# A change to a kernel

A Trainium2 kernel in Tile. Each change is traced through the code before it is run; then its result is given, and at the end why.

## The inputs

From the reference program:

~~~python
D_MODEL = 1024
BATCH = 1
SEQ = 256
DEPTH = 2
N_META = 16
CHUNK = 128
PAD = CHUNK
ROPE_THETA = 10000.0
EPS = 1e-6
LB_FLOOR = 1e-30
RET_HEADS = 4
RET_DK = 128
RET_DV = 256
HG_HEADS = 8
HG_DK = 128
HG_DV = 128
DA_HEADS = 8
DA_DH = 64
DA_DV = 2 * DA_DH
N_BRANCH = 3
BRANCH_WIDTH = 1024
D_FF = 2816
CONV_W = 3
Q_BLOCK = 128
MASK_VALUE = -1e30
RET_QK_W = RET_HEADS * RET_DK
RET_V_W = RET_HEADS * RET_DV
HG_K_W = HG_HEADS * HG_DK
HG_V_W = HG_HEADS * HG_DV
DA_QK_W = DA_HEADS * 2 * DA_DH
DA_V_W = DA_HEADS * DA_DV
IN_SPLITS = (RET_QK_W, RET_QK_W, RET_V_W, RET_V_W, HG_K_W, HG_K_W, HG_V_W, HG_V_W, DA_QK_W, DA_QK_W, DA_V_W, N_BRANCH * D_MODEL)
IN_WIDTH = sum(IN_SPLITS)
F32 = jnp.float32
kernel_name = 'hybrid_retention_hgrn2_diffattn_block'
_drawn_inputs = setup_inputs
def setup_inputs(seed: int = 0) -> dict:
    key = jax.random.key(seed)
    ks = jax.random.split(key, 16)
    def nrm(k, shape, scale):
        return jax.random.normal(k, shape, F32) * scale
    return {
        'x': nrm(ks[0], (BATCH, SEQ, D_MODEL), 1.0),
        'meta': nrm(ks[1], (N_META, D_MODEL), 1.0),
        'norm_mix_g': 1.0 + nrm(ks[2], (DEPTH, D_MODEL), 0.02),
        'w_in': nrm(ks[3], (DEPTH, D_MODEL, IN_WIDTH), D_MODEL ** -0.5),
        'w_branch': nrm(ks[4], (DEPTH, N_BRANCH, BRANCH_WIDTH, D_MODEL), BRANCH_WIDTH ** -0.5),
        'w_out': nrm(ks[5], (DEPTH, D_MODEL, D_MODEL), D_MODEL ** -0.5),
        'hg_lb': nrm(ks[6], (DEPTH, HG_K_W), 0.1),
        'da_lambda': nrm(ks[7], (DEPTH, 4, DA_DH), 0.1),
        'da_subln_g': 1.0 + nrm(ks[8], (DEPTH, DA_DV), 0.02),
        'norm_ffn_g': 1.0 + nrm(ks[9], (DEPTH, D_MODEL), 0.02),
        'w_ffn_in': nrm(ks[10], (DEPTH, D_MODEL, 2 * D_FF), D_MODEL ** -0.5),
        'ffn_conv_w': nrm(ks[11], (DEPTH, CONV_W, 2 * D_FF), CONV_W ** -0.5),
        'ffn_conv_b': nrm(ks[12], (DEPTH, 2 * D_FF), 0.01),
        'w_ffn_out': nrm(ks[13], (DEPTH, D_FF, D_MODEL), D_FF ** -0.5),
        'norm_final_g': 1.0 + nrm(ks[14], (D_MODEL,), 0.02),
    }
def setup_inputs(seed=0):
    import zlib
    import numpy as np
    out = dict(_drawn_inputs(seed))
    spreads = {}
    factors = {'da_subln_g': 4.753,
     'norm_ffn_g': 2.723,
     'ffn_conv_b': 5.683,
     'norm_final_g': 8.311,
     'hg_lb': 8.0}
    for name, (base, spread) in spreads.items():
        noise = np.random.default_rng([zlib.crc32(name.encode()), seed]).standard_normal(out[name].shape)
        drawn = base * np.exp(spread * noise) if base else spread * noise
        out[name] = __import__('jax').numpy.asarray(drawn.astype(out[name].dtype))
    for name, factor in factors.items():
        out[name] = (out[name] * factor).astype(out[name].dtype)
    return out
~~~

## The kernel

This version passes the check below. Parts that the changes do not touch are left out, as marked.

~~~python
import bisect
import heapq
import math
from contextlib import ExitStack
import numpy as np
import concourse.bass as bass
import concourse.tile as tile
from concourse import mybir
from concourse.bass_isa import ReduceOp
F32 = mybir.dt.float32
F32R = mybir.dt.float32r
U8 = mybir.dt.uint8
AF = mybir.ActivationFunctionType
ALU = mybir.AluOpType
PSUM = bass.MemoryType.PSUM
ADD, SUB, MUL = ALU.add, ALU.subtract, ALU.mult
P = 128
DEPTH = 2
META = 16
SEQ = 256
T = META + SEQ
D = 1024
KD = D // P
FF = 2816
FK = FF // P
EPS = 1e-6
THETA = 10000.0
RET_HEADS, RET_DK = 4, 128
DA_DH = 64
MASKED = -1e30
LEVELS = (64, 32, 16, 8, 4, 2, 1)
TAIL = T - 2 * P
BANK = 512
CHUNK_TILES = 8
SLOTS = 14
LEAD = 6.0
MARGIN = 12.0
EARLY = 12.0
DEFER = 4
WARM = 11
MARKS = "+!*"
LATE = 3
HOLD, PULL = 3.0, 8.0
BACK = 0.09
SURE = 0.3
BASE = {"rq": 0, "rk": 4, "rv": 8, "rg": 16, "hq": 24, "hf": 32, "hi": 40, "hg": 48,
        "dq": 56, "dk": 64, "dv": 72, "m0": 80, "m1": 88, "m2": 96}
def _pairs(name, lo, hi):
    return [(name, j) for j in range(lo, hi)]
ORDER = (
    _pairs("hq", 0, 2) + _pairs("hf", 0, 4) + _pairs("hg", 0, 4) + _pairs("hi", 0, 2)
    + [("+hga", 0), ("!hga", 0), ("+hgoa", 0)]
    + _pairs("hq", 2, 4)
    + [("+hgb", 0)]
    + _pairs("rg", 0, 4) + _pairs("rq", 0, 2) + _pairs("rk", 0, 2) + _pairs("hi", 2, 4)
    + _pairs("rv", 0, 4)
    + [("!hgoa", 0), ("+ret", 0)]
    + _pairs("dq", 0, 2) + _pairs("m0", 0, 4)
    + [("!hgb", 0)]
    + _pairs("dv", 0, 2)
    + [("+hgob", 0)]
    + _pairs("dk", 0, 2)
    + [("+daa", 0), ("*b0", 0), ("!ret", 0), ("!hgob", 0)]
    + _pairs("dq", 2, 4) + _pairs("b0", 0, 4) + _pairs("dk", 2, 4) + _pairs("dv", 2, 4)
    + [("+dab", 0)]
    + _pairs("m1", 0, 4)
    + [("*b1", 0)]
    + _pairs("b1", 0, 4)
    + [("*b2", 0), ("!da", 0)]
    + _pairs("m2", 0, 4) + _pairs("b2", 0, 4) + _pairs("wo", 0, 4) + _pairs("fi", 0, 22)
    + _pairs("fo", 0, 4)
)
def _ktiles(name):
    return FK if name == "fo" else KD
def _ks(name):
    ks = list(range(_ktiles(name)))
    if name in BASE or name == "fi":
        return ks
    blocks = [ks[i : i + 4][::-1] for i in range(0, len(ks), 4)]
    if name == "wo":
        blocks[-1] = [5, 4, 7, 6]
    return sum(blocks, [])
def _turns(li):
# ... lines 84 to 87 left out
    if li == 0:
        groups[:2] = [pairs[:2]]
    turned = [[x] for n in (BASE, ("fi",)) for x in [x for x in pairs if x[0] in n][DEFER - 1 : DEFER]]
    out = []
    for group in groups:
        if group == [("fo", 3)]:
            out.append([("fo", 3, k, f) for f in range(2) for k in _ks("fo")])
        else:
# ... lines 96 to 98 left out
            out[-1] += [x + (k, f) for x in group for k in ks[nk // 2 :] for f in range(2)]
            if group in turned:
                out[-1] = out[-1][nk:] + out[-1][:nk]
    if li == DEPTH - 1:
        out.append([("fo", j, k, f) for k in range(FK) for j in range(KD // 2) for f in range(2)])
    return out
STREAM = sum(2 * _ktiles(n) for n, _ in ORDER if n[0] not in MARKS)
LINE = 256
BEGIN = 64
BLOCK = 64
WIDE = 320
ROOM = CHUNK_TILES * P + LINE // 4
T0 = META - 2
FULL = ("rk", "rv", "hf", "hi", "dk", "dv")
APART = (64, 160)
def _places(depth=DEPTH):
# ... lines 115 to 127 left out
    for c in range(0, len(wants), CHUNK_TILES):
        mine = wants[c : c + CHUNK_TILES]
        order, places = list(range(CHUNK_TILES)), [[0] * CHUNK_TILES for _ in range(2)]
        if c // CHUNK_TILES > 1 and None not in mine:
            order.sort(key=lambda i: mine[i][0] % LINE)
        for part in range(2):
            at = 0
# ... lines 135 to 142 left out
def _boxes(*places):
    def box(first, n):
        for inner in (n, 2, 1):
# ... lines 146 to 148 left out
            for at in places:
                at = at[first : first + n]
                one = at[1] - at[0] if inner > 1 else P
                two = at[inner] - at[0] if inner < n else 0
                if one < 1 or two < 0 or any(at[i] != at[0] + i // inner * two + i % inner * one for i in range(n)):
                    break
                dims.append((at[0], two, one))
            if len(dims) == len(places):
                return first, n // inner, inner, dims
# ... lines 158 to 164 left out
def _rope_perm(d):
    out = []
    for q in range(d // 32):
        out += list(range(16 * q, 16 * q + 16))
        out += list(range(d // 2 + 16 * q, d // 2 + 16 * q + 16))
    return np.array(out)
def _columns(name, tile_):
    c = np.arange(tile_ * P, (tile_ + 1) * P)
    if name in ("rq", "rk"):
        return c[_rope_perm(128)]
    if name in ("dq", "dk"):
        p = _rope_perm(64)
        return c[np.concatenate([p, 64 + p])]
    return c
# ... lines 179 to 199 left out
def _rope_tables(d, reps):
    f = np.float32
    inv = f(THETA) ** (-np.arange(0, d, 2, dtype=f) / f(d))
    ang = np.arange(T, dtype=f)[None, :] * inv[:, None].astype(f)
    cos, sin = np.cos(ang).astype(f), np.sin(ang).astype(f)
    perm = _rope_perm(d)
    c = np.concatenate([cos, cos])[perm]
    s = np.concatenate([-sin, sin])[perm]
    return np.tile(c, (reps, 1)), np.tile(s, (reps, 1))
C_COS_R, C_SIN_R, C_COS_D, C_SIN_D, C_MASK, C_IDENT, C_OWN, C_DECT, C_FIRST, C_SUM, C_MAP, C_END = \
    np.cumsum([0, T, T, T, T, T, P, P, P, 4 * META, 4 * META, 2]).tolist()
def _constants():
# ... lines 212 to 219 left out
    def decay(keys, queries):
        gap = (queries[None, :] - keys[:, None]).astype(f)
        d = np.exp(lg[None, :, None] * np.maximum(gap, 0)[:, None, :]) * f(RET_DK ** -0.5)
        return np.where(gap[:, None, :] >= 0, d, 0).astype(f)
# ... lines 224 to 234 left out
    def level(s, keys, queries):
        q, key = np.arange(queries)[None, :], np.arange(keys)[:, None]
        return ((key // (2 * s) == q // s) & (key % (2 * s) < s)).astype(f)
    def odd(keys, queries):
        return (np.arange(keys)[:, None] == 2 * np.arange(queries)[None, :] + 1).astype(f)
    def even(keys, queries):
        return (np.arange(keys)[:, None] == np.arange(queries)[None, :] // 2 * 2).astype(f)
    lev = np.zeros((P, 2 * 64 + 192), f)
    block = [level(s, 32, 16) for s in LEVELS[2:6]] + [odd(32, 16), even(32, 32)]
    lev[:, :112] = np.tile(np.concatenate(block, axis=1), (4, 1))
# ... lines 245 to 247 left out
S_GM, S_GF, S_LB, S_SUB, S_CW, S_CB, S_LAM, S_END = np.cumsum(
    [0, DEPTH * KD, DEPTH * KD, DEPTH * 8, DEPTH, DEPTH * 3 * 2 * FK, DEPTH * 2 * FK,
     DEPTH * 4 * DA_DH]).tolist()
def _small(norm_mix_g, norm_ffn_g, hg_lb, da_subln_g, ffn_conv_w, ffn_conv_b,
           da_lambda):
    def feat(a):
        a = a.reshape(-1, a.shape[-1] // P, P)
        return a.transpose(2, 0, 1).reshape(P, -1)
    parts = [feat(norm_mix_g), feat(norm_ffn_g), feat(hg_lb), feat(da_subln_g),
             feat(ffn_conv_w), feat(ffn_conv_b),
             np.broadcast_to(da_lambda.reshape(1, -1), (P, da_lambda.size))]
    return np.ascontiguousarray(np.concatenate(parts, axis=1))
def _layout(x, meta, norm_mix_g, w_in, w_branch, w_out, hg_lb, da_lambda, da_subln_g,
            norm_ffn_g, w_ffn_in, ffn_conv_w, ffn_conv_b, w_ffn_out, norm_final_g):
    h = np.concatenate([meta, x[0]], axis=0).T.reshape(KD, P, T).transpose(1, 0, 2)
    c, dec, lev = _constants()
    return {
        "h": np.ascontiguousarray(h).reshape(P, KD * T),
        "w": _stream(w_in, w_branch, w_out, w_ffn_in, w_ffn_out),
        "small": _small(norm_mix_g, norm_ffn_g, hg_lb, da_subln_g, ffn_conv_w,
                        ffn_conv_b, da_lambda),
        "const": c, "dec": dec, "lev": lev,
        "gl": np.ascontiguousarray(np.broadcast_to(norm_final_g.reshape(1, D), (P, D))),
    }
class _Op:
    __slots__ = ("engine", "run", "cost", "key", "func", "tiles", "need", "after", "ready", "fed")
    def __init__(self, engine, run, cost, key, func):
        self.engine, self.run, self.cost, self.key, self.func = engine, run, cost, key, func
        self.tiles, self.need, self.after, self.ready, self.fed = set(), 0, [], 0.0, 0.0
class _Plan:
    CROSS = 0.4
    FREE = 0.5
    SWITCH = 1.3
    SETS = {AF.Exp: "le", AF.Ln: "le", AF.Silu: "silu", AF.Sigmoid: "sigmoid"}
    def __init__(self, tc):
        self.tc, self.nc = tc, tc.nc
        self.ops, self.seen, self.tag, self.room = [], {}, {}, {}
        self.key = 0.0
        self.group = None
        self.psum = set()
        self.main = []
    def tile(self, pool, shape, dtype, tag, bufs, name):
        t = pool.tile(shape, dtype, tag=tag, name=name, bufs=bufs)
        n = t.tensor.name
        self.seen[n] = []
        if tag in ("main", "bank", "acc"):
            self.psum.add(n)
        self.tag[n] = tag
        self.room[tag] = bufs
        return t
    def _span(self, ap):
        step = ap.ap[0][0]
        lo = ap.offset % step
        hi = lo + 1 + sum((n - 1) * abs(s) for s, n in ap.ap[1:])
        if ap.tensor.name in self.psum:
            lo, hi = lo // BANK * BANK, -(-hi // BANK) * BANK
        return ap.tensor.name, lo, hi
    def add(self, engine, run, cost, outs, ins, func=None):
        op = _Op(engine, run, cost, self.key, func)
        deps = set()
        for aps, write in ((ins, False), (outs, True)):
            for ap in aps:
                n, lo, hi = self._span(ap)
# ... lines 311 to 330 left out
    def hold(self, *tiles):
        for t in tiles:
            self.ops[-1].tiles.add(t.tensor.name)
    def queue(self, first, last):
        first.need += 1
        last.after.append(first)
    def in_turn(self, ops):
        taken, last = {}, {}
        for op in ops:
            for n in sorted(op.tiles):
                tag = self.tag[n]
                if n in taken:
                    self.queue(op, taken[n])
                    continue
                taken[n] = op
                if last.get(tag, op) is not op:
                    self.queue(op, last[tag])
                last[tag] = op
    def spread(self, ops, a, b):
        total = sum(o.cost + 0.25 for o in ops)
        at = 0.0
        for o in ops:
            o.key = a + (b - a) * at / total
            at += o.cost + 0.25
# ... lines 355 to 372 left out
        def push(op):
            nonlocal count
            count += 1
            heapq.heappush(later[op.engine], (op.ready, count, op))
# ... lines 377 to 379 left out
        def start(op, t):
            want = {}
            for n in op.tiles:
                if n not in held:
                    want[self.tag[n]] = want.get(self.tag[n], 0) + 1
            for tag, k in want.items():
                if len(free[tag]) < k:
                    return None
                t = max(t, sorted(free[tag])[k - 1])
            return t
        def rank(op, t):
            if op.engine == "pe" and op not in mains:
                return op.key - PULL if beside and op.fed + SURE <= t else op.key + HOLD
            late = 8.0 if op.func in self.SETS and self.SETS[op.func] != tables else 0.0
            return op.key + late
# ... lines 395 to 456 left out
    def issue(self):
        order = [None] + self.order()
        with self.tc.manual_schedule():
            for op in order:
                if op is None:
                    self.nc.scalar.preload_act_table_set("natural_log_exp_and_others")
                else:
                    op.run()
class _Engine:
    def __init__(self, plan, engine, name, fixed, each):
        self.plan, self.engine, self.name, self.fixed, self.each = plan, engine, name, fixed, each
    def __getattr__(self, method):
        f = getattr(self.engine, method)
        def call(*args, **kw):
# ... lines 471 to 491 left out
            elif method == "dma_start":
                cost = self.fixed + self.each * n * outs[0].shape[0]
            self.plan.add(self.name, lambda: f(*args, **kw), cost, outs, ins, args[2] if method == "activation" else None)
        return call
class _Weights:
    def __init__(self, plan, pool, w, act, dve, sp):
        self.plan, self.pool, self.w = plan, pool, w
        self.act, self.dve, self.sp = act, dve, sp
        self.used = 0
        self.places = _places()
    def part(self, t, at, two, one, outer, inner):
        return bass.AP(t.tensor, t.offset + at, [list(t.ap[0]), [max(two, 1), outer], [one, inner], [1, P]])
    def next(self):
        c, i = divmod(self.used, CHUNK_TILES)
        self.used += 1
        if i == 0:
            due = self.plan.key
            room = [P, ROOM]
            raw = self.plan.tile(self.pool, [P, CHUNK_TILES * P], F32, "wraw", 3, f"wraw{c}")
            hi = self.plan.tile(self.pool, room, F32R, "whi", 4, f"whi{c}")
            lo = self.plan.tile(self.pool, room, F32R, "wlo", 4, f"wlo{c}")
            self.plan.key = due - LEAD
            pieces = 1 if c > 1 else 2
            for p in range(pieces):
# ... lines 516 to 520 left out
                for first, outer, inner, dims in _boxes(*mine):
                    src = self.part(raw, (p * n + first) * P, inner * P, P, outer, inner)
                    to_hi, to_lo = (self.part(t, *x, outer, inner) for t, x in zip((hi, lo), dims))
                    self.act.activation(to_hi, src, AF.Copy)
                    self.dve.tensor_tensor(out=to_lo, in0=src, in1=to_hi.bitcast(F32), op=SUB)
            self.plan.key = due
            self.cut = hi, lo
        return tuple(t[:, at[i] : at[i] + P] for t, at in zip(self.cut, self.places[c][1]))
    def chunk(self):
        for _ in range(CHUNK_TILES):
            self.next()
        return self.cut
def build(tc, a, depth=DEPTH, probe=None):
    with ExitStack() as ctx:
        plan = _Plan(tc)
        _trace(ctx, tc, plan, a, depth, probe or {})
        plan.issue()
    return plan
def _trace(ctx, tc, plan, a, depth, probe):
# ... lines 540 to 543 left out
    pool = _Engine(plan, nc.gpsimd, "pool", 0.04, 0.85e-3)
    sync = _Engine(plan, nc.sync, "sp", 0.06, 4 / 360e3)
    act_queue = _Engine(plan, nc.scalar, "act", 0.06, 0.0)
    cp = ctx.enter_context(tc.tile_pool(name="cp", bufs=1))
    wp = ctx.enter_context(tc.tile_pool(name="wp", bufs=3))
    sp = ctx.enter_context(tc.tile_pool(name="sp", bufs=SLOTS))
    gp = ctx.enter_context(tc.tile_pool(name="gp", bufs=3))
    tp = ctx.enter_context(tc.tile_pool(name="tp", bufs=2))
    mp = ctx.enter_context(tc.tile_pool(name="mp", bufs=2, space=PSUM))
    bp = ctx.enter_context(tc.tile_pool(name="bp", bufs=2, space=PSUM))
    weights = _Weights(plan, wp, a["w"], act, dve, sync)
    serial = [0]
    def new(pool_, shape, dt, tag, bufs, name):
        serial[0] += 1
        return plan.tile(pool_, shape, dt, tag, bufs, f"{name}_{serial[0]}")
    def fixed(shape, name, dt=F32):
        return new(cp, shape, dt, name, 1, name)
    def slot(name, dt=F32):
        return new(sp, [P, 4 * T], dt, "slot", SLOTS, name)
    def slot4(name, dt=F32):
        return slot(name, dt).rearrange("p (a t) -> p a t", a=4)
    def gate_tile(name):
        return new(gp, [P, KD, T], F32, "gate", 3, name)
    def temp(cols, tag, bufs=2):
        return new(tp, [P, cols], F32, tag, bufs, tag)
    def temp2(tag, bufs=2):
        return temp(2 * T, tag, bufs).rearrange("p (a t) -> p a t", a=2)
    def bank(name):
        return new(bp, [P, 512], F32, "bank", 2, name)
    def acc_bank(name):
        return new(bp, [P, 512], F32, "acc", 2, name)
    def tt(out, x, y, op):
        dve.tensor_tensor(out=out, in0=x, in1=y, op=op)
    def stt(out, x, s, y, op0, op1):
        dve.scalar_tensor_tensor(out=out, in0=x, scalar=s, in1=y, op0=op0, op1=op1)
    def ts(out, x, s1, s2, op0, op1=ALU.bypass):
        dve.tensor_scalar(out=out, in0=x, scalar1=s1, scalar2=s2, op0=op0, op1=op1)
    def pair(t, n=2):
        return t.unsqueeze(1).to_broadcast([t.shape[0], n, t.shape[1]])
    def note(name, t):
        if name in probe:
            sync.dma_start(probe[name], t)
    small = fixed([P, S_END], "small")
    fixed([P, KD], "pad")
    plan.key = -10.0
    sync.dma_start(small[:, :S_LB], a["small"][:, :S_LB])
    h = fixed([P, KD, T], "h")
    for k in range(0, KD, 2):
        plan.key = -9.0 if k == 0 else 1.4 * k - 7.0
        sync.dma_start(h[:, k : k + 2, :].rearrange("p a t -> p (a t)"), a["h"][:, k * T : (k + 2) * T])
    plan.key = 7.0 + EARLY
    sync.dma_start(small[:, S_LB:], a["small"][:, S_LB:])
    plan.key = 12.0 + EARLY
    const = fixed([P, C_END], "const")
    sync.dma_start(const, a["const"])
    ident = const[:, C_IDENT : C_IDENT + P]
    masks = fixed([P, 5 * 64], "masks", U8)
    lev = masks[:, : 2 * 64]
    inner = masks[:64, 2 * 64 :]
    lev_f = slot("levf")[:, : 5 * 64]
    sync.dma_start(lev_f, a["lev"])
    plan.key = 18.0 + EARLY
    dve.tensor_copy(masks, lev_f)
    plan.key = -5.0
    def ones(value, name):
        t = fixed([P, P], name)
        pool.memset(t, value)
        return t
    ones_d = ones(1.0 / D, "ones_d")
    plan.key = -9.5
    warm = bank("warm")
    for _ in range(WARM):
        pe.matmul(warm[:, :P], ones_d, ones_d, start=True, stop=True)
    plan.key = -5.0
    eps = fixed([P, 1], "eps")
# ... lines 619 to 622 left out
    def x_tile(k, folded):
        return tuple(t[:, k % 4, :] for t in xs[1 if k >= 4 else 2 if folded else 0])
# ... lines 625 to 627 left out
    def lambda_init(li):
        return 0.8 - 0.6 * math.exp(-0.3 * li)
    def parameters():
# ... lines 631 to 643 left out
        ts(floor, lbp, 1e-30, None, ALU.max)
        lp = small[:, S_LAM:S_END].rearrange("p (m two d) -> p m two d", two=2, d=DA_DH)
        pr = temp(2 * T, "two_c", 1)[:, : 2 * DEPTH * DA_DH].rearrange("p (m d) -> p m d", d=DA_DH)
        sl = temp(8, "p8")[:, : 2 * DEPTH]
        tt(pr, lp[:, :, 0, :], lp[:, :, 1, :], MUL)
        dve.tensor_reduce(out=sl, in_=pr, axis=mybir.AxisListType.X, op=ADD)
        act.activation(sl, sl, AF.Exp)
        for li in range(DEPTH):
# ... lines 652 to 656 left out
    def rsqrt(out, ms, scale=1.0):
        act.activation(out, ms, AF.Ln, bias=eps, scale=scale)
        act.activation(out, out, AF.Exp, scale=-0.5)
    class Norm:
        def __init__(self, g, first=0, adds=dve):
            self.g, self.first, self.adds = g, first, adds
            self.acc = temp2("sum", 1)[:, :, first:]
            self.rest = None
            self.folded = False
            self.pairs = 0
        def take(self, ks):
            for k in ks:
                hi, lo = x_tile(k, False)
                act.activation(hi, h[:, k, :], AF.Identity, scale=self.g[:, k : k + 1])
                stt(lo, h[:, k, :], self.g[:, k : k + 1], hi.bitcast(F32), MUL, SUB)
        def square(self, ks):
            x = h[:, ks[0] : ks[-1] + 1, self.first :]
            if ks[0] == 0:
                act.activation(self.acc, x, AF.Square)
                return
            sq = temp2("two_c", 1)[:, : len(ks), self.first :]
            act.activation(sq, x, AF.Square)
            if ks[-1] == KD - 1 and len(ks) == 1:
                self.rest = sq[:, 0, :]
            else:
                acc = self.acc[:, : len(ks), :]
                self.adds.tensor_tensor(out=acc, in0=acc, in1=sq, op=ADD)
        def mean(self):
            tt(self.acc[:, 0, :], self.acc[:, 0, :], self.acc[:, 1, :], ADD)
            self.ps = bank("ms")[:, self.first : T]
            pe.matmul(self.ps, ones_d, self.acc[:, 0, :], start=True, stop=self.rest is None)
        def finish(self):
            if self.rest is None:
                self.mean()
            else:
                pe.matmul(self.ps, ones_d, self.rest, start=False, stop=True)
            rsqrt(rstd[:, self.first :], self.ps)
        def next(self):
            self.pairs += 1
            if self.pairs != DEFER + 1:
                return
            self.folded = True
            ys = []
            for k in range(KD):
# ... lines 701 to 705 left out
                plan.key = clock[0] - 6.0 + 0.7 * k
                hi, lo = x_tile(k, True)
                act.activation(hi, y, AF.Identity, scale=self.g[:, k : k + 1])
                stt(lo, y, self.g[:, k : k + 1], hi.bitcast(F32), MUL, SUB)
    def le_set():
        silus = [op for op in plan.ops if op.func == AF.Silu]
        op = plan.add("act", None, 0.0, [], [], AF.Ln)
        for before in silus:
            plan.queue(op, before)
    clock = [0.0]
    ahead = []
    def products(xs, name, j, t0=0):
# ... lines 718 to 721 left out
        tiles = turns.pop(0)
        main = lambda: new(mp, [P, 2, 512], F32, "main", 2, "main")[:, :, t0:T]
        ps = {i: main() for i in sorted({x[1] for x in tiles})}
        to = {x: ps[x[0]][:, x[1], :] for x in {x[1::2] for x in tiles}}
        if (name, j) == ("fo", 3):
            to[j, 1] = main()[:, 1, :]
        cost = 3 * ((T - t0) / 2400 + 0.003)
        left = dict.fromkeys(to, _ktiles(name))
        for _, i, k, f in tiles:
            hi, lo = (x[:, t0:] for x in xs(k))
            begun = left[i, f] < _ktiles(name)
            left[i, f] -= 1
            plan.key = clock[0]
            wh, wl = weights.next()
            def run(o=to[i, f], wh=wh, wl=wl, hi=hi, lo=lo, first=not begun, last=left[i, f] == 0):
                nc.tensor.matmul(o, wh, hi, start=first, stop=False)
                nc.tensor.matmul(o, wh, lo, start=False, stop=False)
                nc.tensor.matmul(o, wl, hi, start=False, stop=last)
            plan.main.append(plan.add("pe", run, cost, [to[i, f]], [wh, wl, hi, lo]))
            clock[0] += cost
        plan.key = clock[0] - 1.0
        if (name, j) == ("fo", 3):
            return [to[j, f] for f in range(2)]
        ahead.extend(ps[i] for i in ps if i != j)
        return ps[j]
    def evacuate(out, ps):
        factor = pair(rstd[:, T - ps.shape[2] :])
        if norm.folded:
            act.activation(out, ps, AF.Copy)
        elif norm.adds is pool and norm.pairs == 1:
            act.activation(out, ps, AF.Copy)
            plan.key += 2.0
            pool.tensor_tensor(out=out, in0=out, in1=factor, op=MUL)
        else:
            tt(out, ps, factor, MUL)
    def rotate(out, ps, table):
        t0 = T - ps.shape[2]
        sh = temp2("two_c", 1)[:, :, t0:]
        dve.stream_shuffle(sh, ps, mask=[(i + 16) % 32 for i in range(32)])
        tt(out, ps, pair(const[:, 2 * table * T + t0 : (2 * table + 1) * T]), MUL)
        tt(sh, sh, pair(const[:, (2 * table + 1) * T + t0 : (2 * table + 2) * T]), MUL)
        tt(out, out, sh, ADD)
    def split(hi, lo, x):
        act.activation(hi, x, AF.Copy)
        tt(lo, x, hi.bitcast(F32), SUB)
    def to_tokens(src, vt, e):
        pt = bank("vt").rearrange("p (f c e) -> p f c e", f=2, c=2)
        for f in range(2):
            for c in range(2):
                pe.transpose(pt[:, f, c, :], src[:, f, c * P : (c + 1) * P], ident)
        for f in range(2):
            act.activation(vt[:, :, e + f * P : e + (f + 1) * P], pt[:, f], AF.Copy)
    def tail_tokens(tails):
        pm = bank("vm")
        pe.transpose(pm[:, :P], tails, ident)
        vs = temp(P, "vs", 4)
        act.activation(vs, pm[:, :P], AF.Copy)
        return vs
    def inverse(r, sq, n):
        pool.partition_all_reduce(r, sq, P, ReduceOp.add)
        rsqrt(r, r, 1.0 / n)
    def split_blocks(name, blocks, t0):
        his, los = [], []
        for x in blocks:
            hi, lo = slot4(name + "hi", F32R), slot4(name + "lo", F32R)
            split(hi[:, :, t0:], lo[:, :, t0:], x[:, :, t0:])
            his.append(hi)
            los.append(lo)
        return lambda k: (his[k // 4][:, k % 4, :], los[k // 4][:, k % 4, :])
    for li in range(depth):
        last = li == depth - 1
        turns = _turns(li)
        t0 = T0 if last else 0
        if li == 0:
            norm = Norm(small[:, S_GM : S_GM + KD], adds=pool)
            for k in range(KD):
                plan.key = 1.4 * k - 4.0
                norm.take([k])
            for j in range(4):
                plan.key = 1.0 + 2.5 * j
                norm.square([2 * j, 2 * j + 1])
            norm.finish()
            plan.key = 45.0 + EARLY
            parameters()
        st = {}
        def ret_tail():
            q, k = (st[n][:, :, 2 * P :].unsqueeze(1).to_broadcast([P, 2, 4, TAIL]) for n in ("rq", "rk"))
            ks = temp(P, "tw")
            twice = lambda t: t.rearrange("p (e h t) -> p e h t", e=2, h=4)
            pool.tensor_copy(twice(ks), k)
            s1 = bank("s1")[:, :P]
            pe.matmul(twice(s1), ks, q, start=True, stop=True)
            w = temp(P, "tw")
            tt(w, s1, const[:, C_DECT : C_DECT + P], MUL)
            o = acc_bank("ro")[:, :P]
            pe.matmul(o, st["rvs"], w, start=True, stop=True)
            st["ro"] = temp(P, "tw")
            act.activation(st["ro"], o, AF.Copy)
        def ret_head(hd):
            q, k, vt, gate = st["rq"], st["rk"], st["rvt"], st["rg"]
            if hd == 0:
                st["dec"] = slot4("dec")
                sync.dma_start(st["dec"].rearrange("p h t -> p (h t)"), a["dec"])
            dec = st["dec"][:, hd, :]
            s1 = bank("s1")
            a1 = temp(T + P + TAIL, "wts")
            parts = ((0, t0, t0, dec[:, t0:]), (P, P, T, dec[:, : P + TAIL]))
            for k0, q0, at, _ in parts:
                pe.matmul(s1[:, at : at + T - q0], k[:, hd, k0 : k0 + P], q[:, hd, q0:], start=True, stop=True)
                plan.hold(a1)
            for _, q0, at, by in parts:
# ... lines 833 to 835 left out
            for e in range(2):
                o = os[e]
                ec = slice((hd * 2 + e) % 4 * P, (hd * 2 + e) % 4 * P + P)
                v = vt[(hd * 2 + e) // 4]
                pe.matmul(o[:, t0:T], v[:, 0, ec], a1[:, t0:T], start=True, stop=False)
                pe.matmul(o[:, P:T], v[:, 1, ec], a1[:, T : T + P + TAIL], start=False, stop=True)
            for e in range(2):
                i = (e * 4 + hd) * TAIL
# ... lines 844 to 854 left out
        def hg_heads(b):
            hs = range(4)
            col = lambda t, hd: t[:, li, 4 * b + hd : 4 * b + hd + 1]
            k, q = st[f"hf{b}"], st[f"hq{b}"]
            total = st[f"he{b}"]
# ... lines 860 to 874 left out
            def halves(t, s, end=2 * P):
                return t[:, :, :end].rearrange("p h (n two s) -> p h n two s", two=2, s=s)
            def right(t, s):
                return halves(t, s, t.shape[2])[:, :, :, 1, :]
            def fill(out, mask, x):
                s = out.shape[3]
                mask = mask.rearrange("p (n s) -> p n s", s=s).unsqueeze(1).to_broadcast([P, 8, 16 // s, s])
                dve.copy_predicated(out, mask, x.rearrange("p g (n s) -> p g n s", s=s))
            def blocks(calls, out, *moving):
                def run():
                    for o, keys, x in calls:
                        nc.tensor.matmul(o, keys, x, start=True, stop=True)
                plan.add("pe", run, 0.02 * len(calls) + 0.3, [out], [k, *moving])
            def quarters(out, moving, x):
                return blocks([(out[32 * t : 32 * t + 32, 2 * hd + c], k[:, hd, c * P + 32 * t : c * P + 32 * t + 32], x(hd, c, t))
                               for hd in hs for c in range(2) for t in range(4)], out, moving)
            extra = slot("extra")
            odd = extra[:, : 8 * P].rearrange("p (h c t) -> p h c t", h=4, c=2)
            act.activation(qt2[:, :, 8:], right(q[:, :, tail], 1)[:, :, :, 0], AF.Copy)
            act.activation(odd[:, :, :, 64:], q[:, :, : 2 * P].rearrange("p h (c n two) -> p h c n two", c=2, two=2)[:, :, :, :, 1], AF.Copy)
            tt(right(q, 1), right(q, 1), right(total, 1), MUL)
            room, at0 = slot("tot"), 0
            for i, s in reversed(list(enumerate(LEVELS))):
                pl = bank("lev")
                wide = pl[:, :256].rearrange("p (g t) -> p g t", g=8)
                some = pl[:, :128].rearrange("p (g t) -> p g t", g=8)
                tokens = lambda c, t: slice(c * P + 32 * t, c * P + 32 * t + 32)
                if s == 1:
                    quarters(wide, q, lambda hd, c, t: q[:, hd, tokens(c, t)])
                    dve.copy_predicated(near, lev[:, 80:112].unsqueeze(1).to_broadcast([P, 8, 32]), wide)
                elif s == 2:
                    act.activation(odd[:, :, :, :64].rearrange("p h c (n s) -> p h c n s", s=2),
                                   q[:, :, : 2 * P].rearrange("p h (c n two s) -> p h c n two s", c=2, two=2, s=2)[:, :, :, :, 1, :], AF.Copy)
                    quarters(wide.rearrange("p g (two t) -> p g two t", two=2), odd,
                             lambda hd, c, t: odd[:, hd, c, :].rearrange("p (two t) -> p two t", two=2)[:, :, 16 * t : 16 * t + 16])
                    fill(right(near, 2), lev[:, 48:64], wide[:, :, :16])
                    fill(right(near, 1), lev[:, 64:80], wide[:, :, 16:])
                elif s < 32:
                    quarters(some.rearrange("p g (n s) -> p g n s", s=s), q, lambda hd, c, t: right(q[:, hd : hd + 1, tokens(c, t)], s)[:, 0])
                    fill(right(near, s), lev[:, 16 * (i - 2) : 16 * (i - 1)], some)
                elif s == 32:
                    for t in range(4):
                        here = slice(32 * t, 32 * t + 32)
                        act.activation(at[here, :, : 2 * P].rearrange("p h (c t) -> p h c t", c=2)[:, :, :, here],
                                       near[here].rearrange("p (h c) t -> p h c t", c=2), AF.Copy)
                    far = some.rearrange("p (h two) t -> p h (two t)", two=2)
                    blocks([(far[64 * n + 32 * c : 64 * n + 32 * c + 32, hd], k[:, hd, c * P + 64 * n : c * P + 64 * n + 32],
                             q[:, hd, c * P + 64 * n + 32 : c * P + 64 * n + 64]) for hd in hs for n in range(2) for c in range(2)], far, q)
                    for n in range(2):
                        for c in range(2):
                            x = far[64 * n + 32 * c : 64 * n + 32 * c + 32]
                            to = at[64 * n : 64 * n + 32, :, c * P + 64 * n + 32 : c * P + 64 * n + 64]
                            if c:
                                act.activation(to, x, AF.Copy)
                            else:
                                dve.tensor_copy(to, x)
                else:
# ... lines 932 to 935 left out
                    for hd in hs:
                        keys = lambda t: k[:, hd, t : t + 32]
                        lanes = [slice(t, t + 32) for t in range(0, P, 32)]
                        calls += [(far[lanes[t], hd, :64], keys(t // 2 * P + t % 2 * 32), q[:, hd, t // 2 * P + 64 : t // 2 * P + P]) for t in range(4)]
                        calls += [(far[lanes[t], hd, 64:], keys(P + 32 * t), last_q[:, hd, :] if t < 2 else q[:, hd, tail]) for t in range(4)]
                    blocks(calls, far, q, last_q)
                    dve.tensor_copy(at[:64, :, 64:P], far[:64, :, :64])
                    act.activation(at[:64, :, P + 64 : 2 * P], far[64:, :, :64], AF.Copy)
                    act.activation(at[:, :, tail], far[:, :, 64:], AF.Copy)
                if s <= 8:
                    act.activation(kt[:, 6 - i, :, :], k[:, :, tail], AF.Copy)
                    if s == 1:
                        act.activation(qt1, q[:, :, tail], AF.Copy)
                    else:
                        to = {2: qt2[:, :, :8], 4: qt4, 8: qt8}[s]
                        act.activation(to.rearrange("p h (n s) -> p h n s", s=s), right(q[:, :, tail], s), AF.Copy)
                end = 2 * P if s > 8 else T
                n = end // (2 * s)
                both = total[:, :, : 2 * n].rearrange("p h (n two) -> p h n two", two=2)
                first = both[:, :, :, 0:1]
                if s == 1:
                    qr = q.rearrange("p h (n two) -> p h n two", two=2)
                    tt(qr, qr, first.to_broadcast([P, 4, n, 2]), MUL)
                else:
# ... lines 960 to 967 left out
            for i, cols in enumerate((slice(0, 128), slice(128, 192))):
                pe.matmul(pm[:, cols], kt[:, 2 * i : 2 * i + 2].rearrange("p l h t -> p (l h t)"), qt[:, cols], start=True, stop=True)
            dve.copy_predicated(am[:64], inner[:, :64], pm[:64, :64])
            low = pm[64:, 64:128].rearrange("p (h t) -> p h t", h=4)
            for s, c, x in ((2, 64, low[:, :, :8]), (1, 96, low[:, :, 8:]), (4, 128, pm[:64, 128:160]), (8, 160, pm[64:, 160:192])):
                if s > 2:
                    x = x.rearrange("p (h t) -> p h t", h=4)
                split_q = lambda t: t.rearrange("p h (n s) -> p h n s", s=s)
                lm = inner[:, c : c + 32].rearrange("p (h t) -> p h t", h=4)
                dve.copy_predicated(right(amh, s), split_q(lm), split_q(x))
            tt(q[:, :, tail], q[:, :, tail], total[:, :, 1:2].to_broadcast([P, 4, TAIL]), MUL)
            ax = temp(4 * (P + TAIL), "ax", 1).rearrange("p (h t) -> p h t", h=4)
            for g in range(2):
                px = bank("px")[:, : 2 * (P + TAIL)].rearrange("p (h t) -> p h t", h=2)
                for j in range(2):
                    pe.matmul(px[:, j, :], k[:, 2 * g + j, :P], q[:, 2 * g + j, P:], start=True, stop=True)
                act.activation(ax[:, 2 * g : 2 * g + 2, :], px, AF.Copy)
            return lambda: hg_outputs(b, am, at, ax)
        def hg_outputs(b, am, at, ax):
            vt = st[f"hvt{b}"]
            pt = bank("ht")[:, : 4 * TAIL]
            pe.matmul(pt, st[f"hvs{b}"], am, start=True, stop=True)
            inside = temp(4 * TAIL, "am", 3)
            act.activation(inside, pt, AF.Copy)
            for hd in range(4):
                g = st["hg"][:, 4 * b + hd, t0:]
                o = acc_bank("ho")
                ec = slice(hd * P, hd * P + P)
                pe.matmul(o[:, t0:P], vt[:, 0, ec], at[:, hd, t0:P], start=True, stop=False)
                pe.matmul(o[:, P:T], vt[:, 0, ec], ax[:, hd, :], start=False, stop=False)
                pe.matmul(o[:, P:T], vt[:, 1, ec], at[:, hd, P:], start=False, stop=True)
                tt(o[:, 2 * P : T], o[:, 2 * P : T], inside[:, hd * TAIL : (hd + 1) * TAIL], ADD)
                sq = temp(T, "hsq")
# ... lines 1001 to 1006 left out
        def da_first(b):
# ... lines 1008 to 1013 left out
            for m in range(2):
                half = slice(64 * m, 64 * m + 64)
                act.activation(qs.rearrange("p (h m q) -> p h m q", h=4, m=2)[half, :, m, :], q[half, :, :META], AF.Copy)
            pool.memset(w, 0.0)
            s = bank("ds")
            pe.matmul(s[:, : 4 * META].rearrange("p (h k) -> p h k", h=4), qs, k[:, :, :META], start=True, stop=True)
            dve.tensor_tensor_reduce(out=p, in0=s[:, : 4 * META], in1=const[:, C_FIRST:C_SUM], scale=1.0,
                                     scalar=-3e38, op0=ADD, op1=ALU.max, accum_out=nm)
# ... lines 1022 to 1024 left out
            tt(cf, cf, fmap[:, li : li + 1], MUL)
            dve.tensor_reduce(out=w[:, :META], in_=p.rearrange("p (h k) -> p k h", h=4), axis=mybir.AxisListType.X, op=ADD)
            ts(w[:, :META], w[:, :META], cf, None, MUL)
            wt = bank("wt")
            pe.matmul(wt[:, : 4 * META], w, const[:, C_SUM:C_MAP], start=True, stop=True)
            st[f"dw{b}"] = temp(4 * META, "am", 3)
            act.activation(st[f"dw{b}"], wt[:, : 4 * META], AF.Copy)
            st[f"dt{b}"], st[f"do{b}"] = (temp(P, n, 1).rearrange("p (g h t) -> p g h t", g=2, h=4) for n in ("dt", "dot"))
        def da_head(b, hd):
            q, k, vt, out = st[f"dq{b}"], st[f"dk{b}"], st[f"dvt{b}"], st[f"da{b}"]
            scale = DA_DH ** -0.5
            a1 = temp(T + P + TAIL, "wts")
            pool.tensor_copy(a1[:, :META], st[f"dw{b}"][:, hd * META : (hd + 1) * META])
            tiles = ((META + P, T, 0), (META, META + P, T))
            sb = [temp(2 * T, tag) for tag in ("two_a", "two_b")]
            ss = [bank("ds") for _ in range(2)]
            red = temp(12, "dm")
            nm, sm, cf = (red[:, 4 * i : 4 * i + 4].rearrange("p (t m) -> p t m", m=2) for i in range(3))
            def scores():
                for q0, nk, at in tiles:
                    for m in range(2):
                        half = slice(64 * m, 64 * m + 64)
                        nc.tensor.matmul(ss[m][:, at : at + nk], q[half, hd, q0 : q0 + P], k[half, hd, :nk], start=True, stop=True)
            plan.add("pe", scores, 0.95, [x[:, : T + P + META] for x in ss], [q[:, hd, :], k[:, hd, :]])
            plan.hold(*sb, a1)
# ... lines 1050 to 1066 left out
            w = sb[0]
            wt = bank("wt")
            def turn(wt=wt, w=w):
                for i, c in enumerate((0, P, T)):
                    nc.tensor.transpose(wt[:, i * P : (i + 1) * P], w[:, c : c + P], ident)
            plan.add("pe", turn, 0.33, [wt[:, : 3 * P]], [w[:, : T + P]])
            act.activation(a1[:, META + P : T + P], wt[:, : 2 * P], AF.Copy)
            act.activation(a1[:, META : META + P], wt[:, 2 * P : 3 * P], AF.Copy)
            for g, c in ((0, 2 * P), (1, T + P)):
                pool.tensor_copy(st[f"dt{b}"][:, g, hd, :], w[:, c : c + TAIL])
            o = acc_bank("do")
            ec = slice(hd * P, hd * P + P)
            pe.matmul(o[:, t0:T], vt[:, 0, ec], a1[:, t0:T], start=True, stop=False)
            pe.matmul(o[:, P + META : T], vt[:, 1, ec], a1[:, T : T + P], start=False, stop=True)
            for g, c in ((0, 2 * P), (1, P)):
                act.activation(st[f"do{b}"][:, g, hd, :], o[:, c : c + TAIL], AF.Copy)
            sub_norm(out[:, hd, t0 : 2 * P], o[:, t0 : 2 * P])
        def sub_norm(out, o):
            n = o.shape[1]
            sq = temp(T, "hsq")[:, :n]
            act.activation(sq, o, AF.Square)
            r = temp(T, "hr")[:, :n]
            inverse(r, sq, P)
            stt(out, o, subg[:, li : li + 1], r, MUL, MUL)
# ... lines 1091 to 1104 left out
        jobs, chains = [], {}
        def behind(f, until, apart=1):
            plan.group = ops = []
            rest = f()
            plan.group = None
            plan.in_turn(ops)
            mine = chains.setdefault(until[:2], [])
            mine.append(ops)
            if len(mine) > apart:
                plan.queue(ops[0], mine[-1 - apart][-1])
            jobs.append((until, clock[0], ops))
            return rest
        def settle(name):
            mine = [x for x in jobs if x[0] == name]
            jobs[:] = [x for x in jobs if x[0] != name]
            n = len(mine)
            for i, (_, begin, ops) in enumerate(mine):
                begin = max(begin, mine[0][1])
                span = clock[0] - MARGIN - begin
                step = span / (n + 1)
                plan.spread(ops, begin + i * step, begin + (i + 2) * step if n > 1 else begin + span)
        def block(name):
            if name not in st:
                st[name] = slot4(name)
            return st[name]
        def values(ps, vt, e):
            src = temp2("vsrc")
            evacuate(src, ps)
            plan.key += 2.0
            to_tokens(src, vt, e)
            return src
# ... lines 1136 to 1164 left out
                def run(o=o, wh=wh, wl=wl, gh=gh, gl=gl, end=k == FK - 1):
                    nc.tensor.matmul(o, gh, wh, start=False, stop=False)
                    nc.tensor.matmul(o, gl, wh, start=False, stop=False)
                    nc.tensor.matmul(o, gh, wl, start=False, stop=end)
# ... lines 1169 to 1345 left out
def kernel(**inputs):
# ... lines 1347 to 1351 left out
    for name, v in arrays.items():
        feed[f"in_{name}"] = v
        args[name] = nc.dram_tensor(f"in_{name}", v.shape, mybir.dt.from_np(v.dtype), kind="ExternalInput").ap()
    args["out"] = nc.dram_tensor("out", (P, 2 * D), F32, kind="ExternalOutput").ap()
# ... lines 1356 to 1361 left out
~~~

## The check

Each version is built for the chip and then run in the instruction-level simulator with its race detector on. The run must end, and the outputs must be finite and agree with the reference within bounds. A version can fail by a data race, a semaphore race, a deadlock, NaN or inf, wrong values, a read of memory that it has not written, or a refusal by the build. The simulator fills memory that was never written with NaN and refuses most reads of bytes that still belong to an earlier tile. Tile gives a tile its slot at its first write; tiles of one tag take their slots in the order in which the code first writes them, while other ready work may be reordered; a deadlock over slots is found when the kernel is built.

## Change 1, to the kernel above

~~~diff
--- before.py
+++ after.py
@@ -10,6 +10,8 @@
 F32 = mybir.dt.float32
 F32R = mybir.dt.float32r
 U8 = mybir.dt.uint8
+BF16 = mybir.dt.bfloat16
+U16 = mybir.dt.uint16
 AF = mybir.ActivationFunctionType
 ALU = mybir.AluOpType
 PSUM = bass.MemoryType.PSUM
@@ -32,7 +34,7 @@
 TAIL = T - 2 * P
 BANK = 512
 CHUNK_TILES = 8
-SLOTS = 14
+SLOTS = 12
 LEAD = 6.0
 MARGIN = 12.0
 EARLY = 12.0
@@ -765,12 +767,19 @@
         act.activation(hi, x, AF.Copy)
         tt(lo, x, hi.bitcast(F32), SUB)
     def to_tokens(src, vt, e):
-        pt = bank("vt").rearrange("p (f c e) -> p f c e", f=2, c=2)
+        def planes(name):
+            return new(tp, [P, 2, 4 * P], U16, name, 2, name)
+        words = lambda t: t.bitcast(U16)
+        by_half = lambda t: words(t).rearrange("p c (x two) -> p c x two", two=2)
+        apart, turned = planes("apart"), planes("turned")
+        for i in range(2):
+            pool.tensor_copy(apart[:, i].rearrange("p (f x) -> p f x", f=2), by_half(src[:, :, : 2 * P])[:, :, :, i])
+        for i in range(2):
+            sync.dma_start(turned[:, i].rearrange("p (b x) -> p b x", x=P), apart[:, i], transpose=True)
         for f in range(2):
-            for c in range(2):
-                pe.transpose(pt[:, f, c, :], src[:, f, c * P : (c + 1) * P], ident)
-        for f in range(2):
-            act.activation(vt[:, :, e + f * P : e + (f + 1) * P], pt[:, f], AF.Copy)
+            for i in range(2):
+                pool.tensor_copy(by_half(vt[:, :, e + f * P : e + (f + 1) * P])[:, :, :, i],
+                                 turned[:, i, 2 * P * f : 2 * P * (f + 1)].rearrange("p (c x) -> p c x", c=2))
     def tail_tokens(tails):
         pm = bank("vm")
         pe.transpose(pm[:, :P], tails, ident)
~~~

### Trace

1. The diff, hunk by hunk.
   - Hunk 1 adds the names `BF16` and `U16`. Only `U16` is used in the printed lines.
   - Hunk 2 lowers `SLOTS` from 14 to 12, which is the `bufs` of pool `sp` and of tag "slot".
   - Hunk 3 rewrites `to_tokens`. The "vt" tile of tag "bank", four PE transposes and two ScalarE copies go. New are tags "apart" and "turned" in `tp`, each [128, 2, 512] U16 with 2 buffers, two Pool copies out of `src`, two transposing DMAs on `sync`, and four Pool copies into `vt`.

2. Space. One slot is 4*272*4 = 4352 bytes per partition, so two fewer free 8704 bytes. One new tile is 2*512*2 = 2048 bytes, and two tags with two buffers take 8192. The total falls by 512 bytes, and one PSUM user disappears. The space question closes.

3. Legality of the Pool copies. `src` is a `temp2` tile in SBUF. `vt` was a ScalarE destination and a matmul operand, so it lies in SBUF too. No Pool operand is in PSUM. U16 to U16 passes through fp32 at worst, and values up to 65535 lie below 2^24, so each half-word is exact. U16 bits carry no NaN meaning, so nothing is altered.

4. Shapes of the first copy. `src[:, :, : 2 * P]` is [128, 2, 256] F32. As U16 it is [128, 2, 512], the split gives [128, 2, 256, 2], and index i leaves [128, 2, 256]. The destination `apart[:, i]` is [128, 512], seen as [128, 2, 256]. These agree. Column f*256 + c*128 + t of plane i holds half i of token c*128 + t of feature tile f. The step of two elements is 4 bytes, and U16 starts at 2-byte offsets are element-aligned.

5. Legality of the DMA transpose. The Trainium skill's DMA page asks for HWDGE, an SBUF destination, 2-byte elements, a partition dim that is a multiple of 16 and 32-byte alignment. The issuer is `sync`, the destination `turned`, and there are 128 partitions. Plane 1 begins 1024 bytes after plane 0. The page's dtype line names bf16 and fp16 as examples of 2-byte types; whether a builder check rejects U16 is not shown. No cast occurs, since both sides are U16.

6. Meaning of the transpose. The destination is [128, 4, 128] and the source [128, 512]. The natural reading is turned[x, b, p] = apart[p, b*128 + x], with b = 2f + c. Trip f=0 reads columns 0..255, which are b=0,1, thus c=0,1. Trip f=1 reads 256..511, b=2,3. The result goes to `vt[:, c, e + f*128 + x]`. The removed code wrote `pt[:, f, c, :]` from `src[:, f, c*P:...]` to the same columns. Both planes i=0,1 are written, so every word of `vt` gets both halves. The order in which blocks are laid down by the DMA is not printed, but this shape leaves one sensible reading.

7. Does the wrapper accept these calls? `call` runs `f(*args, **kw)`, so `transpose=True` reaches the DMA. The collection of outs and ins is left out. Earlier `sync.dma_start` calls pass the two operands in the same positions.

8. Is dependency tracking hurt by the bitcast? `_span` counts elements: `lo = ap.offset % step`. For a U16 view every number doubles against F32 views of the same tile. For `src`, the evacuation spans about [0, 544). The copy spans from i to 1 + i + 2*272 + 2*255 = 1055 + i. They overlap, so the copy follows the evacuation.

9. For `vt` the doubling matters more. With e=256 the U16 writes start at 2*256 + 256f = 512 or 768. An F32 read `vt[:, 0, ec]` for column block 3 spans [384, 512). That misses both, although the true writer is e=256, f=1. So in the planner's graph this matmul has no edge from its own writer. Column block 1, [128, 256), likewise misses the write starting at 256. Could the planner issue the read first, so that unwritten bytes are read?

10. Testing that against `ORDER`. `hi` pairs 0-1 come before "+hga" and `hg_outputs` is traced only at "+hgoa", depending on `at` and `ax` from `hg_heads`. `rv` 3 writes the second `rvt`, read by heads 2 and 3 of the `ret_head` work, which `settle` spreads up to "!ret", many product groups later. `dv` 2-3 precede "+dab", and heads 1 and up follow whole softmax heads. In each case the matmul also needs `a1` or `at`, made after long chains. The chunk-1 read starts one chunk further on, in a range the doubled spans reach. The margin is many microseconds against roughly two DMA latencies, so the missing edge does not show an inversion. Real semaphores are Tile's, which works from the accesses in issue order. The question stays a risk, not a finding; `order` is left out.

11. Two transposing streams? The skill warns that transposes from different streams corrupt each other. All transposes printed are on `sync`, and Tile serializes transposes. Plain loads of weights on the same queue need nothing by the same page.

12. Lifetimes of new tags. A call writes both halves of `apart`, transposes both, then reads both halves of `turned`. Two buffers let call n+2 reuse the tile of call n, whose readers do not depend on call n+2. No cycle arises within the tags. `apart` and `turned` are registered through `plan.tile`, so `tag` and `room` know them.

13. Neighbours. The removed PE transposes waited on `ident` and on the "bank" tile; those waits go with them. The Pool queue now holds copies waiting on DMA, and the `sync` queue holds transposes waiting on Pool. Issue follows one planned order through `plan.issue`, and each wait points to earlier work, so mutual blocking does not follow.

14. Twelve slots. Near the `rv` pairs, live candidates are `rq`, `rk`, two `rvt`, `dec`, and for the second half `hq1`, `hf1`, `he1`, `hvt1`, `at`, "extra", "tot": twelve or more. Excess demand delays a first write until an older tile frees, and `start` returns None while no slot is free. Side work such as `hg_outputs` frees slots, and `in_turn` keeps a group's tiles in order. A stuck set is possible, since several allocations are left out, but none is derived.

15. Weighing. Mapping, exactness and space close. The open risks are a slot deadlock at build with 12 slots, a builder refusal of the U16 transpose, and an inverted `vt` read from the doubled spans. None is certain. The riskiest new access is the `vt` read against its U16 write; the `ORDER` distance between value pairs and their readers, with Tile's dependency tracking, closes it. The forecast is a pass, with deadlock the main alternative.

Verdict before the run: it passes the check (chance of passing: 63 in 100).

### Result

The version passed the check.

## Why change 1 passed

A near version produced NaN or inf:

~~~text
NonfiniteError: apart_56_197 has 241 nan elements, 0.36773681640625%
~~~

From that version to this one:

~~~diff
--- before.py
+++ after.py
@@ -769,10 +769,10 @@
     def to_tokens(src, vt, e):
         def planes(name):
-            return new(tp, [P, 2, 4 * P], BF16, name, 2, name)
+            return new(tp, [P, 2, 4 * P], U16, name, 2, name)
         words = lambda t: t.bitcast(U16)
         by_half = lambda t: words(t).rearrange("p c (x two) -> p c x two", two=2)
         apart, turned = planes("apart"), planes("turned")
         for i in range(2):
-            pool.tensor_copy(words(apart[:, i]).rearrange("p (f x) -> p f x", f=2), by_half(src[:, :, : 2 * P])[:, :, :, i])
+            pool.tensor_copy(apart[:, i].rearrange("p (f x) -> p f x", f=2), by_half(src[:, :, : 2 * P])[:, :, :, i])
         for i in range(2):
             sync.dma_start(turned[:, i].rearrange("p (b x) -> p b x", x=P), apart[:, i], transpose=True)
@@ -780,5 +780,5 @@
             for i in range(2):
                 pool.tensor_copy(by_half(vt[:, :, e + f * P : e + (f + 1) * P])[:, :, :, i],
-                                 words(turned[:, i, 2 * P * f : 2 * P * (f + 1)]).rearrange("p (c x) -> p c x", c=2))
+                                 turned[:, i, 2 * P * f : 2 * P * (f + 1)].rearrange("p (c x) -> p c x", c=2))
     def tail_tokens(tails):
         pm = bank("vm")
~~~

The easiest place to break was the element type of `apart` and `turned`. The planes hold halves of float32 words, and a low half is 16 mantissa bits with no float meaning. The passing line `return new(tp, [P, 2, 4 * P], U16, name, 2, name)` labels them as integers, so no half can count as NaN.

The near version declared them `BF16`. Its Pool copies already used U16 views through `words(...)`, so the same bits were stored; what differed was the tile's type, which is also the type of the `dma_start` operands. The message names `apart`: 241 / 0.0036773681640625 = 65536 = 128 * 512, exactly one plane. Random 16-bit patterns read as bf16 are NaN in 1/256 * 127/128 of cases, about 254 of 65536. So the plane is likely the low halves (i = 0), and the operation likely the transposing read; the message names neither.

The deciding rule is the simulator's: the check judges the bits by the type of the view through which they are read, here that of the `dma_start` operand, which takes no bitcast and so has the tile's declared type. The Trainium skill's DMA page asks the transpose for 2-byte elements and names bf16 and fp16; the pass shows that the build and simulator take U16, and settles nothing about the chip. The BF16 form on a chip is not run.

The trace in hindsight. The forecast was right. Step 3 decided it: "U16 bits carry no NaN meaning". Step 6 has one false index: "`vt[:, c, e + f*128 + x]`". In its own formula turned[x, b, p], x is the token, which is the partition of `vt`; the column is e + f*128 + p. Step 15 says the `ORDER` distance "with Tile's dependency tracking, closes it"; step 10 itself has that tracking follow issue order, so it cannot close an inversion. Steps 7, 9, 10 and 14 rest on left-out lines, and step 14's slot list is a guess. The pass settles, for build and simulator, the U16 transpose, its block order and the 12 slots; in this plan no `vt` read came ahead of its write. Whether the planner lacks that edge stays open.

To carry over. When a change splits float32 words into 16-bit halves and moves them through tiles, check that each read of the low halves that the simulator's finite-value check judges, such as that of the DMA operands here, goes through an integer view, because that check on a read through a bf16 view can take mantissa bits as NaN.
